# A change to a kernel

A Trainium2 kernel in raw Bass. Each change is traced through the code before it is run; then its result is given, and at the end why.

## The inputs

From the reference program:

~~~python
D_MODEL = 1024
BATCH = 1
SEQ = 512
DEPTH = 2
N_META = 16
EXPAND = 2
D_INNER = EXPAND * D_MODEL
N_A = DEPTH // 2
N_B = DEPTH - N_A
GLA_HEADS = 4
GLA_DK_TOTAL = D_INNER // 2
GLA_HEAD_K = GLA_DK_TOTAL // GLA_HEADS
GLA_HEAD_V = D_INNER // GLA_HEADS
GLA_GATE_RANK = 16
GLA_GATE_NORMALIZER = 16.0
GLA_CHUNK = 16
GLA_IN_COLS = 2 * GLA_DK_TOTAL + D_INNER + GLA_GATE_RANK + D_INNER
FOX_HEADS = 16
FOX_HEAD_DIM = D_INNER // FOX_HEADS
FOX_BLOCK = 128
FOX_IN_COLS = 2 * D_INNER
KV_COLS = 2 * D_INNER + FOX_HEADS
RMS_EPS = 1e-6
NEG_INF = -1e30
kernel_name = "gla_fox_yoco_meta_hybrid"
_drawn_inputs = setup_inputs
def setup_inputs(seed: int = 0) -> dict:
    key = jax.random.key(seed)
    ks = jax.random.split(key, 16)
    f32 = jnp.float32
    nrm = lambda k, shape, scale: jax.random.normal(k, shape, f32) * scale
    return {
        "x": nrm(ks[0], (BATCH, SEQ, D_MODEL), 1.0),
        "meta_tokens": nrm(ks[1], (N_META, D_MODEL), 1.0),
        "norm_g": 1.0 + nrm(ks[2], (DEPTH, D_MODEL), 0.02),
        "gla_w_in": nrm(ks[3], (N_A, D_MODEL, GLA_IN_COLS), D_MODEL ** -0.5),
        "gla_w_gate_up": nrm(ks[4], (N_A, GLA_GATE_RANK, GLA_DK_TOTAL), GLA_GATE_RANK ** -0.5),
        "gla_b_gate": nrm(ks[5], (N_A, GLA_DK_TOTAL), 0.02),
        "gla_head_norm_g": 1.0 + nrm(ks[6], (N_A, GLA_HEAD_V), 0.02),
        "gla_w_out": nrm(ks[7], (N_A, D_INNER, D_MODEL), 0.5 * D_INNER ** -0.5),
        "kv_norm_g": 1.0 + nrm(ks[8], (D_MODEL,), 0.02),
        "fox_w_kv": nrm(ks[9], (D_MODEL, KV_COLS), D_MODEL ** -0.5),
        "fox_b_forget": nrm(ks[10], (FOX_HEADS,), 0.02),
        "fox_w_in": nrm(ks[11], (N_B, D_MODEL, FOX_IN_COLS), D_MODEL ** -0.5),
        "fox_w_out": nrm(ks[12], (N_B, D_INNER, D_MODEL), 0.5 * D_INNER ** -0.5),
        "final_norm_g": 1.0 + nrm(ks[13], (D_MODEL,), 0.02),
    }
def setup_inputs(seed=0):
    import zlib
    import numpy as np
    out = dict(_drawn_inputs(seed))
    spreads = {}
    factors = {'norm_g': 4.274,
     'gla_b_gate': 8.0,
     'gla_head_norm_g': 8.0,
     'kv_norm_g': 8.0,
     'fox_b_forget': 8.0,
     'final_norm_g': 2.746}
    for name, (base, spread) in spreads.items():
        noise = np.random.default_rng([zlib.crc32(name.encode()), seed]).standard_normal(out[name].shape)
        drawn = base * np.exp(spread * noise) if base else spread * noise
        out[name] = __import__('jax').numpy.asarray(drawn.astype(out[name].dtype))
    for name, factor in factors.items():
        out[name] = (out[name] * factor).astype(out[name].dtype)
    return out
~~~

## The kernel

This version passes the check below. Parts that the changes do not touch are left out, as marked.

~~~python
import concourse.bass as bass
from concourse import mybir
from contextlib import ExitStack
F32 = mybir.dt.float32
F32R = mybir.dt.float32r
I32 = mybir.dt.int32
ALU = mybir.AluOpType
ACT = mybir.ActivationFunctionType
AX = mybir.AxisListType
P = 128
D_MODEL = 1024
D_INNER = 2 * D_MODEL
META = 16
SEQ = 512
T = META + SEQ
HALF = T // 2
KT = D_MODEL // P
BLK = 128
NBLK = SEQ // BLK
# ... lines 20 to 27 left out
FOX_HEADS = 16
FOX_Q_SCALE = (D_INNER // FOX_HEADS) ** -0.5
YT = D_INNER // P
EPS = 1e-6
LO_RING, HI_RING = 6, 4
# ... lines 33 to 35 left out
C_ONES = C_HEAD + FOX_HEADS
# ... lines 37 to 48 left out
KEYS = [META + BLK * (b + 1) for b in range(NBLK)]
SUB_AT = [sum(KEYS[:b]) for b in range(NBLK)]
SUB_ALL = sum(KEYS)
PR_W = [BLK * (b + 2) for b in range(NBLK - 1)] + [T]
# ... lines 53 to 59 left out
ROOTS = ["x", "h0", "h1", "h2", "h3", "x2"]
HS = SEQ // 2
VH = 4
S0, NS = 2, 12
WARM = 12
R_HI, R_MID, R_LO, R_ALL = 0, 32, 64, 64 + META
ROOT_AT, CUM_AT = 272, 432
def gla_strips(h):
    return [f"Q{h}0", f"Q{h}1", f"K{h}0", f"K{h}1", f"V{h}0", f"R{h}0", f"V{h}1", f"R{h}1", f"V{h}2", f"R{h}2", f"V{h}3", f"R{h}3"]
def gla_jobs(h):
    first = ["Q00", "Q01", "K00", "G00", "G01"] if h == 0 else [f"Q{h}0", f"G{h}1", f"Q{h}1", f"K{h}0"]
    return (first + [f"K{h}1", f"V{h}0", f"R{h}0", f"X{h}0", f"V{h}1", f"R{h}1", f"V{h}2", f"A{h}0", f"X{h}1", f"R{h}2",
                     f"A{h}1", f"X{h}2", f"V{h}3", f"A{h}2", f"X{h}3", f"R{h}3", f"A{h}3"] + ([f"G{h + 1}0"] if h + 1 < GLA_HEADS else []))
def strassen(h):
    return S0 <= h < NS
def fox_group(h):
# ... lines 76 to 82 stand in the diff
    ends = [] if group is None else [f"m{group}"]
    jobs += [f"a{h}"] + ends if strassen(h + 1) else ends + [f"q{h + 1}", f"a{h}"]
# ... lines 85 to 97 stand in the diff
_last = {}
for _job in JOBS:
    _area = None
    if _job[0] == "A" or _job in ("LOW", "G00", "G01"):
        PLACE[_job] = 4
    elif _job[0] == "a":
        PLACE[_job] = 7
    elif _job[0] == "u":
        PLACE[_job] = 8
    elif _job[0] in "XG" or _job in ("K00", "LOWF"):
        PLACE[_job] = 6
    elif _job[0] == "k":
        PLACE[_job] = 2
    elif _job[0] == "m":
        PLACE[_job], _area = (0, 0) if _job == "m0" else (3, 2)
    elif _job[0] == "q":
        PLACE[_job] = 0
    elif _job[0] == "r":
        PLACE[_job] = 1
    elif _job[0] == "w":
        PLACE[_job] = 2 - 2 * (int(_job[1:]) % 2)
    else:
        PLACE[_job] = 2 * (_slots % 2)
        _slots += 1
    _area = PLACE[_job] if _area is None else _area
# ... lines 123 to 129 stand in the diff
AT = {c: n for n, c in enumerate(LOADED)}
LOADS = [sum(CHUNKS[m][0] != "e" for m in range(n % LO_RING, n + 1, LO_RING)) for n in range(len(CHUNKS))]
PRODUCTS = (1, 5, 2, 6, 7, 4, 3)
def made(h, product):
    return len(PRODUCTS) * (h - S0) + PRODUCTS.index(product) + 1
OUTPUTS = ("11", "n5", "m", "22", "21", "12")
def output(h, name):
    return len(OUTPUTS) * (h - S0) + OUTPUTS.index(name) + 1
def span(j):
    return BLK * j, min(BLK, T - BLK * j)
def two(ap):
    return ap.rearrange("p (h n) -> p h n", h=2)
def program(nc, xT, consts, vecs, w_low, w_up, w_all, w_f, out, rows_out):
    with ExitStack() as c:
        def sb(name, shape, dt=F32, on=c):
            return on.enter_context(nc.sbuf_tensor(name, shape, dt))
# ... lines 146 to 157 left out
        with ExitStack() as one:
            y = sb("y", [P, YT, T], F32, one)
            raw = sb("raw", [P, LO_RING, CH], F32, one)
        y_lo = sb("y_lo", [P, YT, T], F32R)
        w_lo = sb("w_lo", [P, LO_RING, CH], F32R)
# ... lines 163 to 202 left out
        with ExitStack() as one:
# ... lines 204 to 206 left out
            with ExitStack() as two_:
# ... lines 208 to 211 left out
                with ExitStack() as three:
# ... lines 213 to 218 left out
                    cum_t = sb("cum_t", [P, NBLK, FOX_HEADS], F32, three)
# ... lines 220 to 223 left out
                    pr1 = sb("pr1", [P, PR_W[1]], F32, three)
# ... lines 225 to 231 left out
                    sb("f_rest", [P, 2 * KT * T - 2 * SEQ - 2 * T - VH * P - SUB_ALL - NBLK * FOX_HEADS - 2 * AF_ALL - PR_W[1] - 3 * NBLK - CH], F32, three)
# ... lines 233 to 236 left out
                    pr = [sb(f"pr{b}", [P, PR_W[b]], F32, three) if b != 1 else pr1 for b in range(NBLK)]
# ... lines 238 to 241 left out
        fb, f_a, f_t, f_u = (y[0:FOX_HEADS, i, :] for i in (15, 14, 13, 12))
# ... lines 243 to 246 left out
        t_rows = [[sub[:, 0:BANK], sub[:, BANK:2 * BANK]], [pr[2][:, 0:BANK], pr[3][:, 0:BANK]]]
# ... lines 248 to 285 left out
        sums = nc.dram_tensor("sums", (FOX_HEADS, T), F32, kind="Internal").ap()
        h_loaded = [sem(f"h_loaded{k}") for k in range(KT)]
        w_loaded = [sem(f"w_loaded{n}") for n in range(LO_RING)]
# ... lines 289 to 315 left out
        f_copied, f_sum, f_logit, f_act, f_min, f_log, f_cum, cum_done, cum_made, sums_kept, sub_made, pads = (
            sem(n) for n in ("f_copied", "f_sum", "f_logit", "f_act", "f_min", "f_log", "f_cum", "cum_done",
                             "cum_made", "sums_kept", "sub_made", "pads"))
# ... lines 319 to 329 left out
        def wait_slot(pe, job):
            b = BEFORE[job]
            if b is None:
# ... lines 333 to 336 left out
            elif b == "LOWF":
                pe.wait_ge(f_sum, 3)
            elif kind in "GQKVRXA":
# ... lines 340 to 342 left out
                elif kind == "Q":
                    pe.wait_ge(q_made, 2 * h + n + 1)
                elif kind == "K":
                    pe.wait_ge(k_made, 2 * h + n + 1)
                elif kind == "V":
                    pe.wait_ge(vt_made, 4 * h + n + 1)
                elif kind == "R":
                    pe.wait_ge(r_made, 4 * h + n + 1)
                elif kind == "X":
# ... lines 352 to 354 left out
            else:
# ... lines 356 to 358 left out
                elif kind == "w":
                    pe.wait_ge(o_made, n + 1)
                elif kind == "k":
                    pe.wait_ge(kf_made, n + 1)
                elif kind == "q":
                    pe.wait_ge(qlo_made, n + 1)
                elif kind == "m":
                    pe.wait_ge(end_sum, 3 * (n + 1))
                elif kind == "r":
# ... lines 368 to 370 left out
        def wait_chunk_used(eng, n):
            name = CHUNKS[n]
            if name[0] == "u":
                g, part = int(name[1]), int(name[2])
                if part < VH - 1:
                    eng.wait_ge(u_used, (VH - 1) * g + part + 1)
                else:
                    eng.wait_ge(job_done, JOB[f"u{g}"] + 1)
            elif name[0] in "rqe" and strassen(int(name[1:])):
                eng.wait_ge(prod_done, made(int(name[1:]), {"r": 2, "e": 3, "q": 4}[name[0]]))
            elif name[0] not in "Ww":
                eng.wait_ge(job_done, JOB[name] + 1)
            elif name[2] == "b":
# ... lines 384 to 390 left out
        def _(sp):
            def load(n):
                if n >= LO_RING:
                    wait_chunk_used(sp, n - LO_RING)
                sp.dma_start(raw[:, n % LO_RING, :], w_all[AT[CHUNKS[n]]]).then_inc(w_loaded[n % LO_RING], 16)
# ... lines 396 to 406 left out
            sp.dma_start(f_raw[:], w_f).then_inc(f_loaded, 16)
            sp.wait_ge(up_hi, 1)
            sp.wait_ge(g_stack_zeroed, 1)
            for r in (R_HI, R_MID):
                sp.dma_start(up_stack[r:r + RANK, :].bitcast(F32), up_h.bitcast(F32)).then_inc(up_stacked, 16)
            sp.wait_ge(up_lo, 1)
            sp.dma_start(up_stack[R_LO:R_LO + RANK, :].bitcast(F32), up_l.bitcast(F32)).then_inc(up_stacked, 16)
            def spread_sums(h):
                if h:
                    sp.wait_ge(biased, NBLK * h)
                else:
                    sp.wait_ge(f_cum, 1)
                    sp.dma_start(sums, fb).then_inc(sums_kept, 16)
                    sp.wait_ge(sums_kept, 16)
                for b in range(NBLK):
# ... lines 422 to 428 stand in the diff
            keep = {CHUNK[f"W{d + 1}b"] + LO_RING: d for d in range(1, KT - 1)}
            keep.update({CHUNK["W1b"] + LO_RING: 0, CHUNK["k0"] + LO_RING: KT - 1})
            for n in range(4, len(CHUNKS)):
                if n in spread:
                    spread_sums(spread[n])
                if n in keep:
                    d = keep[n]
                    sp.wait_ge(h_made, d + 1)
                    sp.dma_start(h_keep[:, d, :], hT[:, d, META:T]).then_inc(h_kept, 16)
                if n == CHUNK["w0b"] + LO_RING:
                    done(sp, f"a{FOX_HEADS - 1}")
                    for d in range(KT):
                        sp.dma_start(hT[:, d, META:T], h_keep[:, d, :]).then_inc(h_loaded[d], 16)
                if n in spill:
                    h = spill[n]
# ... lines 444 to 461 left out
        def _(pool):
            nc.gpsimd.memset(y_lo[0:R_ALL, 12:15, :].bitcast(F32), 0.0).then_inc(g_stack_zeroed, 1)
            pool.wait_ge(cst_loaded, 16)
            def mask_sums(h):
                for b in range(NBLK):
                    pool.wait_ge(sub_loaded[b], 16 * (h + 1))
                    diag = sub[:, SUB_AT[b] + KEYS[b] - BLK:SUB_AT[b] + KEYS[b]]
                    nc.gpsimd.tensor_tensor(diag, diag, above, ALU.add).then_inc(sub_made, 1)
            mask_sums(0)
            for h in range(FOX_HEADS):
                if h + 1 < FOX_HEADS:
                    mask_sums(h + 1)
        @block.scalar
        def _(act):
            def split(n):
# ... lines 477 to 481 left out
                else:
                    act.wait_ge(w_loaded[n % LO_RING], 16 * LOADS[n])
                    if name[0] == "q" and strassen(int(name[1:])):
# ... lines 485 to 487 left out
                nc.scalar.activation(w_hi[:, n % HI_RING, :], raw[:, n % LO_RING, :], ACT.Copy).then_inc(hi_made, 1)
            def ahead(name):
                split(CHUNK[name] + AHEAD)
            hi_next = [CHUNK[f"W{KT - 1}b"] + AHEAD + 1]
            def split_to(name):
                while hi_next[0] <= CHUNK[name]:
                    split(hi_next[0])
                    hi_next[0] += 1
# ... lines 496 to 604 left out
            def gla_square(h, v):
# ... lines 606 to 608 left out
                elif h:
# ... lines 610 to 710 left out
            H = FOX_HEADS
# ... lines 712 to 736 left out
            def end_groups_out(g):
                done(act, f"m{g}")
                for n, part in enumerate(end_groups(g)[1:]):
                    r = 32 * (n + 1)
                    nc.scalar.activation(part, bank(slot(f"m{g}"), 0, VH * P, r, r + META), ACT.Copy).then_inc(end_copied, 1)
# ... lines 742 to 757 left out
            def softmax(h):
                for b in range(NBLK):
# ... lines 760 to 762 left out
                    v = pr[b][:, 0:KEYS[b]]
                    nc.scalar.activation(v, v, ACT.Exp, scale=-1.0, bias=top[:, b:b + 1], accum_out=tot[:, b:b + 1]).then_inc(prob_made, 1)
            def scale_probs(h):
                for b in range(NBLK):
                    act.wait_ge(inv_made, NBLK * h + b + 1)
                    v = pr[b][:, 0:KEYS[b]]
                    nc.scalar.activation(v, v, ACT.Copy, scale=inv[:, b:b + 1]).then_inc(prob_scaled, 1)
            def fox_gate(h):
                if strassen(h):
# ... lines 772 to 796 left out
                    nc.scalar.activation(z_hi[:, i, :], y[:, i, 0:SEQ], ACT.Copy).then_inc(zhi_made, 1)
            done(act, "LOWF")
            x = slot("LOWF")
            for r, part in ((32, f_a), (64, f_t), (96, f_u)):
                nc.scalar.activation(two(part), psum[r:r + H, x * BANK:(x + 2) * BANK].rearrange("p (h n) -> p h n", h=2)[:, :, 0:HALF],
                                     ACT.Copy).then_inc(f_copied, 1)
            end_groups_out(0)
            split_to("u02")
            act.wait_ge(x2_normed, 1)
            nc.scalar.activation(x2h[:, 0:4, :], x2n[:, 0:4, :], ACT.Copy).then_inc(x2h_made, 1)
            act.wait_ge(f_logit, 1)
            nc.scalar.activation(f_t, fb, ACT.Abs, bias=vec[0:H, B_F:B_F + 1]).then_inc(f_act, 1)
            act.wait_ge(f_act, 1)
            nc.scalar.activation(f_t, f_t, ACT.Exp, scale=-1.0).then_inc(f_act, 1)
            keys_hi(0)
            act.wait_ge(f_act, 2)
# ... lines 813 to 824 stand in the diff
                nc.scalar.activation(t_hi[:, n], t_raw[:, n], ACT.Copy).then_inc(thi_made, 1)
            for h in range(H):
                g = fox_group(h)
                if h + 1 < H and strassen(h + 1):
                    n = h + 1
                    split_to(f"r{n}")
                    if n == S0:
                        sum_hi_first(n)
                    split_to(f"q{n}")
                    softmax(h)
                    scale_probs(h)
                    fox_gate(h)
                    split_to(f"e{n}")
                    keep_first(n)
                    keys_hi(n)
                    if g is None:
                        split_to(f"k{n + 1}")
                    probs_hi(h)
                    if g is None:
                        summed_queries_hi(n)
                        if strassen(n + 1):
                            split_to(f"r{n + 1}")
                            sum_hi_first(n + 1)
                    else:
                        split_to(f"u{g}1")
                        summed_queries_hi(n)
                        end_groups_out(g)
                        split_to(f"u{g}2")
                        end_values_hi(g)
                        split_to(f"u{g}3")
                        split_to(f"k{n + 1}")
                        split_to(f"r{n + 1}")
                        sum_hi_first(n + 1)
                        split_to(f"q{n + 1}")
                        fox_values_hi(g)
# ... lines 860 to 865 stand in the diff
                    z_high(8, 11)
                softmax(h)
# ... lines 868 to 873 stand in the diff
                    z_high(11, 12)
                fox_gate(h)
                if h + 1 < H:
                    keys_hi(h + 1)
                else:
                    split_to(CHUNKS[CHUNK["w0a"] + AHEAD])
                probs_hi(h)
                if h + 1 == H:
                    z_high(12, H - 1)
                if h == H - 2:
                    done(act, f"k{H - 1}")
                    z_high(0, 4)
                if h + 1 < H:
# ... lines 887 to 895 stand in the diff
                    end_values_hi(g)
                    split_to(f"r{h + 1}")
                    split_to(f"k{h + 2}")
                    fox_values_hi(g)
                    split_to(f"q{h + 2}")
                if h == H - 2:
                    z_high(4, 8)
            ahead("w0b")
            z_high(H - 1, H)
            for d in range(KT - 1):
                if d:
                    ahead(f"w{d}a")
                act.wait_ge(o_made, d + 1)
                if d >= 2:
                    act.wait_ge(acc_made, KT - 1 + max(1, d - 2))
# ... lines 911 to 937 left out
        def _(dve):
            def split(n):
# ... lines 940 to 943 left out
                if name[0] == "r" and strassen(int(name[1:])):
                    dve.wait_ge(sum_made, 4 * (int(name[1:]) - S0 + 1))
                nc.vector.tensor_tensor(w_lo[:, n % LO_RING, :], raw[:, n % LO_RING, :], w_hi[:, n % HI_RING, :].bitcast(F32),
                                        ALU.subtract).then_inc(lo_made, 1)
            def ahead(name):
                split(CHUNK[name] + AHEAD)
            lo_next = [CHUNK["u00"]]
            def split_to(name):
                while lo_next[0] <= CHUNK[name]:
                    split(lo_next[0])
                    lo_next[0] += 1
# ... lines 955 to 1114 left out
            def gla_out(h, v):
# ... lines 1116 to 1123 left out
                elif v > 1:
# ... lines 1125 to 1219 left out
            for d in range(KT):
# ... lines 1221 to 1228 left out
                elif d > 1:
# ... lines 1230 to 1240 left out
            H = FOX_HEADS
# ... lines 1242 to 1244 left out
            x = slot("LOWF")
            dve.wait_ge(f_copied, 1)
            tt(two(fb), halves(x, H), two(f_a), ALU.add, f_sum)
            for n, part in enumerate((f_t, f_u)):
                dve.wait_ge(f_copied, n + 2)
                dve.wait_ge(f_sum, n + 1)
                tt(fb, fb, part, ALU.add, f_sum)
            done(dve, "m0")
            split_to("u00")
            inverse("x2", rstd[:])
            def fox_key(h):
                done(dve, f"k{h}")
                if h:
                    dve.wait_ge(khi_made, h)
                    dve.wait_ge(klo_made, h)
                    if strassen(h - 1):
                        dve.wait_ge(qhi_made, h)
                        dve.wait_ge(qlo_made, h)
                nc.vector.scalar_tensor_tensor(two(fkf[:]), halves(slot(f"k{h}")), -FOX_Q_SCALE if strassen(h) else FOX_Q_SCALE, two(rstd[:]),
                                               op0=ALU.mult, op1=ALU.mult).then_inc(kf_made, 1)
            def keys_lo(h):
                dve.wait_ge(khi_made, h + 1)
                dve.wait_ge(kf_made, h + 1)
                tt(fk_lo[:], fkf[:], fk_hi[:].bitcast(F32), ALU.subtract, klo_made)
            def queries_lo(h):
                dve.wait_ge(qhi_made, h + 1)
                tt(fq_lo[:], bank(slot(f"q{h}")), fq_hi[:].bitcast(F32), ALU.subtract, qlo_made)
# ... lines 1272 to 1275 left out
            def weight_sums(h):
                i = h - S0
                r, q, e = (CHUNK[f"{x}{h}"] for x in "rqe")
                w11, w12 = raw[:, r % LO_RING, 0:CH // 2], raw[:, r % LO_RING, CH // 2:CH]
                w21, w22 = raw[:, q % LO_RING, 0:CH // 2], raw[:, q % LO_RING, CH // 2:CH]
                s2, s4 = raw[:, e % LO_RING, 0:CH // 2], raw[:, e % LO_RING, CH // 2:CH]
                for n in (r, q):
                    dve.wait_ge(w_loaded[n % LO_RING], 16 * LOADS[n])
# ... lines 1284 to 1288 left out
                wait_chunk_used(dve, e - LO_RING)
# ... lines 1290 to 1330 left out
            def fox_values_lo(g):
                for n, b in enumerate(U_ORDER):
                    dve.wait_ge(fvhi_made, NBLK * g + n + 1)
                    nc.vector.scalar_tensor_tensor(fv_lo[:, b, :], bank(4 + b), rtok[:, b:b + 1], fv_hi[:, b, :].bitcast(F32),
                                                   op0=ALU.mult, op1=ALU.subtract).then_inc(fvlo_made, 1)
            def scores(b):
                return (bank(7, 272, 416), bank(7, 0, 272), bank(6, 0, 400), halves(4))[b]
            def subtract_sums(h, b):
                n = KEYS[b]
# ... lines 1340 to 1343 left out
                o, off = pr[b][:, 0:n], sub[:, SUB_AT[b]:SUB_AT[b] + n]
# ... lines 1345 to 1347 left out
            def maximum(h, b):
# ... lines 1349 to 1351 left out
                nc.vector.tensor_reduce(top[:, b:b + 1], pr[b][:, 0:KEYS[b]], op=ALU.min, axis=AX.X).then_inc(max_made, 1)
# ... lines 1353 to 1366 left out
                        dve.wait_ge(prob_scaled, NBLK * h)
                    nc.vector.reciprocal(inv[:, b:b + 1], tot[:, b:b + 1]).then_inc(inv_made, 1)
            def probs_lo(h):
                if h:
                    done(dve, f"a{h - 1}")
                for n, (src, c0, c1, rows) in enumerate(((bank(4), 0, 512, P), (bank(5, 0, 416), 512, 928, P),
                                                         (bank(5, 416, 448, 0, META), 1376, 1408, META), (bank(6, 0, 448), 928, 1376, P))):
                    dve.wait_ge(ahi_made, 4 * h + n + (2 if n == 1 else 1))
                    lo = a_lo[:, c0:c1] if rows == P else a_hi[R_MID:R_MID + META, c0:c1]
                    tt(lo, src, a_hi[0:rows, c0:c1].bitcast(F32), ALU.subtract, alo_made)
            def fox_out(h):
                done(dve, f"a{h}")
                dve.wait_ge(fsilu_made, h + 1)
                tt(y_row(h), bank(slot(f"a{h}")), fsr(h), ALU.mult, fy_made)
            def z_low(n0, n1):
                for i in range(n0, n1):
# ... lines 1383 to 1389 stand in the diff
                   ALU.mult, x2_normed)
            x11, x12, x21, x22 = quarter(x2n, 0, 0), quarter(x2n, 0, 1), quarter(x2n, 1, 0), quarter(x2n, 1, 1)
            def token_sums(late):
                if not late:
                    dve.wait_ge(x2_normed, 2)
                    tt(t_raw[:, 0], x11, x12, ALU.subtract, t_made)
                    dve.wait_ge(t_made, 1)
                    nc.vector.scalar_tensor_tensor(t_raw[:, 1], t_raw[:, 0], -1.0, x22, op0=ALU.mult, op1=ALU.subtract).then_inc(t_made, 1)
                else:
                    dve.wait_ge(sums_kept, 16)
                    tt(t_raw[:, 2], x22, x12, ALU.subtract, t_made)
                    dve.wait_ge(t_made, 2)
                    nc.vector.scalar_tensor_tensor(t_raw[:, 3], t_raw[:, 1], -1.0, x21, op0=ALU.mult, op1=ALU.subtract).then_inc(t_made, 1)
            def token_sums_lo(n):
                dve.wait_ge(thi_made, n + 1)
                tt(t_lo[:, n], t_raw[:, n], t_hi[:, n].bitcast(F32), ALU.subtract, tlo_made)
            def norm_lo(n):
# ... lines 1407 to 1449 stand in the diff
                    n = h + 1
                    if h >= S0:
                        last_sum_of(h)
                        split_to(f"r{n}")
                    maxima(h)
                    split_to(f"r{n}")
                    if n == S0 or fox_group(h - 1) is None:
                        sum_lo_first(n)
                    if h + 1 == S0:
                        token_sums_lo(3)
                    probs_inverse(h)
                    fox_key(n)
                    split_to(f"q{n}")
                    keys_lo(n)
                    split_to(f"e{n}")
# ... lines 1465 to 1467 left out
                    if g is None:
# ... lines 1469 to 1471 left out
                        if strassen(h + 2):
                            weight_sums(h + 2)
                    else:
# ... lines 1475 to 1477 left out
                        split_to(f"u{g}0")
                        end_values_sum(g)
                        split_to(f"u{g}1")
                        end_values_lo(g)
                        split_to(f"u{g}2")
                        split_to(f"u{g}3")
                        weight_sums(h + 2)
                        split_to(f"k{n + 1}")
                        split_to(f"r{n + 1}")
                        sum_lo_first(n + 1)
                        split_to(f"q{n + 1}")
                        fox_values_lo(g)
                    continue
                if strassen(h):
                    last_sum_of(h)
# ... lines 1493 to 1511 stand in the diff
                    split_to(CHUNKS[CHUNK["w0a"] + AHEAD])
                probs_lo(h)
                if h + 1 == H:
                    z_low(12, H - 1)
                if h == H - 2:
                    z_low(0, 4)
                elif g is not None:
                    done(dve, f"m{g}")
                    split_to(f"u{g}1")
                elif S0 < h + 1 < H:
                    split_to(CHUNKS[CHUNK[f"q{h + 1}"] + AHEAD])
                if h + 1 < H:
                    queries_lo(h + 1)
                fox_out(h)
                if h == 0:
                    weight_sums(S0)
                if h == H - 2:
                    split_to(CHUNKS[CHUNK[f"q{h + 1}"] + AHEAD])
                if g is not None:
# ... lines 1531 to 1536 left out
                    fox_values_lo(g)
                    split_to(f"q{h + 2}")
                if h == H - 2:
                    z_low(4, 8)
            z_low(H - 1, H)
            ahead("w0b")
            for d in range(KT - 1):
# ... lines 1544 to 1551 left out
                elif d > 1:
# ... lines 1553 to 1596 left out
        def _(pe):
            def weights(name):
                n = CHUNK[name]
                pe.wait_ge(lo_made, n + 1)
                return w_hi[:, n % HI_RING, :].rearrange("p (k n) -> p k n", n=P), w_lo[:, n % LO_RING, :].rearrange("p (k n) -> p k n", n=P)
            def project(parts, w, x, ktiles, first, last, before=None):
                for k in ktiles:
                    if before is not None:
# ... lines 1605 to 1613 left out
            def strip(job, x, before=None):
                w = weights(job)
                wait_slot(pe, job)
                project(whole(job), w, x, range(KT), 0, KT - 1, before).then_inc(job_done, 1)
            def strip_late(job, x):
                w = weights(job)
                wait_slot(pe, job)
                project([(bank(slot(job)), 0, SEQ)], w, x, range(KT), 0, KT - 1).then_inc(job_done, 1)
# ... lines 1622 to 1632 left out
            def head_sum(h):
# ... lines 1634 to 1636 left out
                for n in range(2):
                    for part in range(2):
                        i = nc.tensor.matmul(halves(4)[:, n, :], ones_r[:], sum_parts[:, part, n * HALF:(n + 1) * HALF], start=part == 0, stop=part == 1)
# ... lines 1640 to 1661 left out
            def gla_scores(h):
# ... lines 1663 to 1673 left out
                def tile(j, u, kind, t):
# ... lines 1675 to 1678 left out
                    elif kind == "32":
# ... lines 1680 to 1748 left out
            strip("Q01", x1)
# ... lines 1750 to 1761 left out
            for h in range(GLA_HEADS):
                if h:
                    strip(f"Q{h}0", x1)
                    gate_logits(h, 1)
                    head_sum(h - 1)
                    strip(f"Q{h}1", x1)
                strip(f"K{h}0", x1, None if h else first_norm)
                strip(f"K{h}1", x1, None if h else first_gates)
                strip(f"V{h}0", x1)
                if h == 0:
                    pe.wait_ge(cst_loaded, 16)
                strip(f"R{h}0", x1)
                gla_transposed(h, 0)
                strip(f"V{h}1", x1)
                strip(f"R{h}1", x1)
                gla_scores(h)
                strip(f"V{h}2", x1)
                gla_attend(h, 0)
                gla_transposed(h, 1)
                strip(f"R{h}2", x1)
                gla_attend(h, 1)
                gla_transposed(h, 2)
                strip(f"V{h}3", x1)
                gla_attend(h, 2)
                gla_transposed(h, 3)
                strip(f"R{h}3", x1)
# ... lines 1788 to 1809 left out
            xk, xq = (zh[:], zl[:]), (x2h[:], x2l[:])
            w = weights("k0")
            wait_slot(pe, "k0")
            project(whole("k0"), w, xk, range(0, KT - 2), 0, KT - 1, lambda k: pe.wait_ge(zl_made, k + 1))
# ... lines 1814 to 1817 left out
            wait_slot(pe, "LOWF")
            low_rank("LOWF", f_w[:], range(KT)).then_inc(job_done, 1)
            def end_values(g):
# ... lines 1821 to 1823 left out
                for k in range(KT):
                    if k % 2 == 0:
                        n = CHUNK[f"u{g}{k // 2}"]
                        pe.wait_ge(w_loaded[n % LO_RING], 16 * LOADS[n])
                    r = 32 * (k % 4)
                    w = raw[:, CHUNK[f"u{g}{k // 2}"] % LO_RING, :].rearrange("p (k n) -> p k n", k=2)
# ... lines 1830 to 1832 left out
            project(whole("k0"), w, xk, range(KT - 2, KT), 0, KT - 1, lambda k: pe.wait_ge(zl_made, k + 1)).then_inc(job_done, 1)
            def sums_by_token():
                pe.wait_ge(f_cum, 1)
                pe.wait_ge(rtok_made, 4)
                for b in range(NBLK):
                    i = nc.tensor.transpose(bank(slot("m0") + 1, CUM_AT + FOX_HEADS * b, CUM_AT + FOX_HEADS * (b + 1)),
                                            fb[:, META + BLK * b:META + BLK * (b + 1)], ident[0:FOX_HEADS, 0:FOX_HEADS])
                i.then_inc(cum_done, 1)
            def fox_values(g):
                if g:
                    pe.wait_ge(alo_made, 4 * VH * g)
                else:
                    pe.wait_ge(f_sum, 3)
                    pe.wait_ge(rooted, len(ROOTS))
                for part in range(VH):
                    n = CHUNK[f"u{g}{part}"]
                    pe.wait_ge(lo_made, n + 1)
                    w = [m.rearrange("p (k n) -> p k n", k=2) for m in (w_hi[:, n % HI_RING, :], w_lo[:, n % LO_RING, :])]
# ... lines 1851 to 1857 stand in the diff
                            if g and k == 0 and b == NBLK - 1:
                                pe.wait_ge(fy_made, VH * g)
                            for a, p in ((0, 0), (0, 1), (1, 0)):
                                i = nc.tensor.matmul(bank(4 + b), xk[a][:, k, b * BLK:(b + 1) * BLK], w[p][:, k % 2, :], start=k == a == p == 0,
                                                     stop=k == KT - 1 and a == 1)
                    if part < VH - 1:
# ... lines 1864 to 1869 stand in the diff
            def fox_scores(h):
                pe.wait_ge(klo_made, h + 1)
                pe.wait_ge(qlo_made, h + 1)
                if h:
                    pe.wait_ge(alo_made, 4 * h)
                    pe.wait_ge(fy_made, h)
                for b in range(NBLK):
                    if h % VH == 0:
                        pe.wait_ge(fvlo_made, NBLK * (h // VH) + (1, 1, 2, 4)[b])
                    bk, c0 = S_AT[b]
                    n = KEYS[b]
                    cols = slice(b * BLK, (b + 1) * BLK)
                    parts = [(bank(bk, c0, c0 + n), 0, n)] if b < NBLK - 1 else [(bank(4, 0, HALF), 0, HALF), (bank(5, 0, HALF), HALF, T)]
                    for o, k0, k1 in parts:
                        nc.tensor.matmul(o, fq_hi[:, cols], fk_hi[:, k0:k1], start=True, stop=False)
                        nc.tensor.matmul(o, fq_hi[:, cols], fk_lo[:, k0:k1], start=False, stop=False)
                        i = nc.tensor.matmul(o, fq_lo[:, cols], fk_hi[:, k0:k1], start=False, stop=True)
                    i.then_inc(score_done, 1)
            def transpose_probs(h):
                if h == 0:
                    pe.wait_ge(pads, NBLK - 1)
                pe.wait_ge(prob_scaled, NBLK * (h + 1))
                for j in range(NBLK):
                    bk, c0 = PT_AT[j]
                    c0 += 32 if j else 0
                    for b in range(j, NBLK):
                        nc.tensor.transpose(bank(bk, c0, c0 + BLK), pr[b][:, BLK * j:BLK * j + BLK], ident)
                        c0 += BLK
                for j in range(1, NBLK + 1):
                    bk, c0 = PT_AT[j]
                    rows = BLK if j < NBLK else META
                    i = nc.tensor.transpose(bank(bk, c0, c0 + 32, 0, rows), pr[j - 1][96:P, BLK * j:BLK * j + rows], ident[96:P, 96:P])
# ... lines 1902 to 1917 left out
            H = FOX_HEADS
# ... lines 1919 to 1924 left out
            def late_part(job, ktiles):
                w = weights(job)
                return project([(bank(slot(job)), 0, SEQ)], w, xq, ktiles, 0, KT - 1)
            def product(o, w, k0, x):
                for k in range(KT // 2):
                    for a, b in PARTS:
                        i = nc.tensor.matmul(o, w[a][:, k0 + k, :], x[b][:, k, :], start=k == a == b == 0, stop=k == KT // 2 - 1 and a == 1)
                i.then_inc(prod_done, 1)
            x11, x12, x21, x22 = ([quarter(x, k, t) for x in xq] for k in range(2) for t in range(2))
            mt1, mt2, t3, t4 = ([t_hi[:, n], t_lo[:, n]] for n in range(4))
            s1w = [m[:].rearrange("p (k n) -> p k n", n=P) for m in (s1_hi, s1_lo)]
            def key_part(h, ktiles):
                return project(whole(f"k{h}"), weights(f"k{h}"), xk, ktiles, 0, KT - 1)
# ... lines 1938 to 1956 left out
                product(bank(0, HS, SEQ), w, 0, t3)
                pe.wait_ge(kf_made, h + 1)
                product(bank(2, 0, HS), w, 4, t4)
            def last_product(h):
                pe.wait_ge(out_made, output(h, "22"))
                product(bank(0, 0, HS), weights(f"e{h}"), 4, x22)
            for h in range(H):
                n = 4 if h % VH == 0 else 0 if strassen(h) else 2
                if h == 0:
                    pe.wait_ge(rtok_made, 4)
                    pe.wait_ge(cum_made, 1)
                if strassen(h):
                    pe.wait_ge(out_made, output(h, "21"))
                    wait_slot(pe, f"k{h + 1}")
                    if n:
# ... lines 1972 to 1983 stand in the diff
                        out_late(0, "a", range(0, 8), z_ready).then_inc(half_done, 1)
                last = fox_group(h) is not None
                if h + 1 < H and strassen(h + 1):
                    first_products(h + 1)
                    transpose_probs(h)
                    middle_products(h + 1)
                    pe.wait_ge(out_made, output(h + 1, "11"))
                    fox_attend(h)
                    if last:
                        end_values(fox_group(h))
                    last_product(h + 1)
                    if last:
                        fox_values(fox_group(h))
                    continue
                if strassen(h):
                    pe.wait_ge(out_made, output(h, "12"))
                transpose_probs(h)
# ... lines 2001 to 2007 stand in the diff
                    out_late(1, "a", range(0, 8)).then_inc(half_done, 1)
                fox_attend(h)
                if last:
                    fox_values((h + 1) // VH)
            out_late(0, "b", range(12, 15), z_ready)
            out_late(1, "b", range(8, 12))
            out_late(0, "b", range(15, 16), z_ready).then_inc(job_done, 1)
            out_late(1, "b", range(12, 16)).then_inc(job_done, 1)
            for d in range(2, KT - 1):
                wait_slot(pe, f"w{d}")
                out_late(d, "a", range(0, 8)).then_inc(half_done, 1)
                out_late(d, "b", range(8, 16)).then_inc(job_done, 1)
            def last_part(half, part, ktiles):
                w = weights(f"w{KT - 1}{part}")
                return project([(bank(slot(f"w{KT - 1}") + half, 0, HS), half * HS, half * HS + HS)], w, zs, ktiles, 0, 15)
# ... lines 2023 to 2056 left out
def kernel(x, meta_tokens, norm_g, gla_w_in, gla_w_gate_up, gla_b_gate, gla_head_norm_g, gla_w_out, kv_norm_g,
# ... lines 2058 to 2065 left out
    def strip(w, c0, n=P):
        return w[:, c0:c0 + n].reshape(KT, P, n).transpose(1, 0, 2).reshape(P, KT * n)
    def rows(w, r0, nk, c0, n):
        return w[r0:r0 + nk * P, c0:c0 + n].reshape(nk, P, n).transpose(1, 0, 2).reshape(P, nk * n)
# ... lines 2070 to 2073 left out
    chunks = []
    for name in LOADED:
        n = int("".join(x for x in name if x.isdigit()))
        if name[0] in "Ww":
            half_rows = name[-1] == "b"
            chunks.append(rows(wo1 if name[0] == "W" else wo2, CH * half_rows, KT, n * P, P))
        elif name[0] in "QKVR":
            h, t = int(name[1]), int(name[2])
            base, per_head = {"Q": (0, CT), "K": (o_k, CT), "V": (o_v, VT), "R": (o_r, VT)}[name[0]]
            chunks.append(strip(w1, base + (h * per_head + t) * P))
        elif name[0] == "u":
            g, part = int(name[1]), int(name[2])
            chunks.append(rows(wkv, 2 * part * P, 2, D_INNER + g * VH * P, VH * P))
        else:
            w, base = {"k": (wkv, 0), "q": (w2, 0), "r": (w2, D_INNER)}[name[0]]
            chunks.append(strip(w, base + n * P))
# ... lines 2090 to 2094 left out
    vec[0:FOX_HEADS, B_F] = arr(fox_b_forget)
# ... lines 2096 to 2102 left out
    for h in range(FOX_HEADS):
# ... lines 2104 to 2106 left out
    ins = {
# ... lines 2108 to 2110 left out
        "w_low": strip(w1, o_low, RANK).reshape(P, KT, RANK),
        "w_up_": arr(gla_w_gate_up)[0],
        "w_all": np.stack(chunks),
        "w_f": strip(wkv, 2 * D_INNER, FOX_HEADS).reshape(P, KT, RANK),
# ... lines 2115 to 2124 left out
~~~

## The check

Each version is built for the chip and then run in the instruction-level simulator with its race detector on. The run must end, and the outputs must be finite and agree with the reference within bounds. A version can fail by a data race, a semaphore race, a deadlock, NaN or inf, wrong values, a read of memory that it has not written, or a refusal by the build. The simulator fills memory that was never written with NaN and refuses most reads of bytes that still belong to an earlier tile. The race detector takes semaphore waits and drains, with what follows from them, as order. Queue order serves between TensorE's matmuls and transposes, except in the row-tile case below; on another engine it does not order a compute instruction's write after an earlier compute instruction's read, whatever the distance. It also counts as data races, when nothing orders them, two engines on one PSUM bank and 32-partition quadrant, reads included; two matmuls from different row tiles of one tiling mode into one bank and quadrant; and two Pool instructions in which different Q7 cores both read or both write the same 16 partitions, the cores being counted from each operand's start partition. A wait on an engine's compute instruction covers its earlier compute instructions. Most reads of SBUF or PSUM bytes last written under another tensor's name are refused, padding included.

## Change 1, to the kernel above

~~~diff
--- before.py
+++ after.py
@@ -76,7 +76,9 @@
     return (h + 1) // VH if h + 1 < FOX_HEADS and (h + 1) % VH == 0 else None
 def fox_step(h):
     group = fox_group(h)
-    jobs = [] if strassen(h) else [f"r{h}"]
+    if h == 0:
+        return ["r0", "q1", "r1", "a0"]
+    jobs = [] if h <= 1 or strassen(h) else [f"r{h}"]
     if h + 1 == FOX_HEADS:
         return jobs + [f"a{h}"]
     jobs += [f"k{h + 1}"]
@@ -85,13 +87,15 @@
     return jobs + ([] if group is None else [f"u{group}"])
 def fox_chunks(h):
     group = fox_group(h)
-    chunks = [] if strassen(h) else [f"r{h}"]
+    if h == 0:
+        return ["r0", "q1", "r1"]
+    chunks = [] if h <= 1 or strassen(h) else [f"r{h}"]
     if h + 1 < FOX_HEADS:
         chunks += [f"k{h + 1}"]
         chunks += [f"r{h + 1}", f"q{h + 1}", f"e{h + 1}"] if strassen(h + 1) else [f"q{h + 1}"]
     return chunks + ([] if group is None else [f"u{group}{c}" for c in range(VH)])
 JOBS = (["LOW"] + [j for h in range(GLA_HEADS) for j in gla_jobs(h)] + [f"W{d}" for d in range(KT)]
-        + ["LOWF", "m0", "k0", "u0", "q0"] + [j for h in range(FOX_HEADS) for j in fox_step(h)] + [f"w{d}" for d in range(KT)])
+        + ["LOWF", "m0", "k0", "u0", "k1", "q0"] + [j for h in range(FOX_HEADS) for j in fox_step(h)] + [f"w{d}" for d in range(KT)])
 JOB = {j: n for n, j in enumerate(JOBS)}
 PLACE, BEFORE = {}, {}
 _slots = 0
@@ -123,7 +127,7 @@
     BEFORE[_job] = _last.get(_area)
     _last[_area] = _job
 CHUNKS = ([c for h in range(GLA_HEADS) for c in gla_strips(h)] + [f"W{d}{half}" for d in range(KT) for half in "ab"]
-          + ["k0", "u00", "u01", "u02", "u03", "q0"] + [x for h in range(FOX_HEADS) for x in fox_chunks(h)]
+          + ["k0", "u00", "u01", "u02", "u03", "k1", "q0"] + [x for h in range(FOX_HEADS) for x in fox_chunks(h)]
           + [f"w{d}{half}" for d in range(KT) for half in "ab"])
 CHUNK = {c: n for n, c in enumerate(CHUNKS)}
 LOADED = [c for c in CHUNKS if c[0] != "e"]
@@ -422,7 +426,7 @@
                     n = KEYS[b]
                     sp.dma_start(sub[:, SUB_AT[b]:SUB_AT[b] + n], sums[h:h + 1, 0:n].to_broadcast([P, n])).then_inc(sub_loaded[b], 16)
             spread = {CHUNK["u01"] + LO_RING: 0}
-            spread.update({CHUNK[f"k{h}"] + LO_RING: h for h in range(1, FOX_HEADS)})
+            spread.update({CHUNK[f"k{h}" if h > 1 else "q1"] + LO_RING: h for h in range(1, FOX_HEADS)})
             spill = {CHUNK["r1"] + LO_RING: 0}
             spill.update({CHUNK[f"q{h + 1}"] + LO_RING: h for h in range(1, NS - 1)})
             back = {CHUNK[f"e{NS - 1}"] + LO_RING + 1 + h // 2: h for h in range(0, NS - 1, 2)}
@@ -813,12 +817,11 @@
             nc.scalar.activation(f_t, f_t, ACT.Ln, bias=1.0).then_inc(f_act, 1)
             act.wait_ge(x2_normed, 2)
             nc.scalar.activation(x2h[:, 4:8, :], x2n[:, 4:8, :], ACT.Copy).then_inc(x2h_made, 1)
-            split_to("u03")
+            split_to("k1")
             end_values_hi(0)
-            split_to("q0")
             split_to("r0")
-            split_to("k1")
             fox_values_hi(0)
+            split_to("q1")
             queries_hi(0)
             act.wait_ge(t_made, 4)
             for n in range(4):
@@ -860,6 +863,8 @@
                     continue
                 if strassen(h):
                     split_to(f"q{h + 1}")
+                elif h == 0:
+                    split_to("r1")
                 else:
                     split_to(CHUNKS[CHUNK[f"r{h}"] + AHEAD])
                 if h + 1 == H:
@@ -868,6 +873,8 @@
                 scale_probs(h)
                 if g is not None:
                     split_to(f"u{g}0")
+                elif h == 0:
+                    split_to("k2")
                 elif h + 1 < H:
                     split_to(CHUNKS[CHUNK[f"k{h + 1}"] + AHEAD])
                 else:
@@ -887,9 +894,11 @@
                     if g is not None:
                         split_to(f"u{g}1")
                         end_groups_out(g)
-                    else:
+                    elif h:
                         split_to(CHUNKS[CHUNK[f"q{h + 1}"] + AHEAD])
                     queries_hi(h + 1)
+                    if h == 0:
+                        split_to("r2")
                 if g is not None:
                     split_to(f"u{g}2")
                     split_to(f"u{g}3")
@@ -1383,7 +1392,6 @@
                     dve.wait_ge(zhi_made, i + 1)
                     tt(z_lo[:, i, :], y[:, i, 0:SEQ], z_hi[:, i, :].bitcast(F32), ALU.subtract, zlo_made)
             dve.wait_ge(rstd_made, 6)
-            fox_key(0)
             def norm(n):
                 dve.wait_ge(x2g_made, KT)
                 tt(x2n[:, 4 * n:4 * n + 4, :], x2g[:, 4 * n:4 * n + 4, :], rstd[:, META:T].rearrange("p (a n) -> p a n", a=1).to_broadcast([P, 4, SEQ]),
@@ -1407,43 +1415,44 @@
                 dve.wait_ge(x2h_made, n + 1)
                 dve.wait_ge(x2_normed, n + 1)
                 tt(x2l[:, 4 * n:4 * n + 4, :], x2n[:, 4 * n:4 * n + 4, :], x2h[:, 4 * n:4 * n + 4, :].bitcast(F32), ALU.subtract, x2l_made)
+            split_to("u01")
             dve.wait_ge(f_sum, 3)
             tt(fb, fb, rstd[0:H, :], ALU.mult, f_logit)
+            fox_key(0)
             norm(0)
-            split_to("u01")
             dve.wait_ge(f_logit, 1)
             dve.wait_ge(f_act, 1)
             nc.vector.tensor_scalar(fb, fb, vec[0:H, B_F:B_F + 1], 0.0, ALU.add, ALU.min).then_inc(f_min, 1)
+            split_to("u02")
             norm(1)
-            keys_lo(0)
-            for b in range(NBLK - 1):
-                nc.vector.memset(pr[b][:, KEYS[b]:PR_W[b]], 0.0).then_inc(pads, 1)
             dve.wait_ge(f_act, 3)
             dve.wait_ge(f_min, 1)
             tt(f_t, fb, f_t, ALU.subtract, f_log)
             dve.wait_ge(f_log, 1)
             nc.vector.tensor_tensor_scan(fb, ones[0:H, 0:1].to_broadcast([H, T]), f_t, 0.0, ALU.mult, ALU.add).then_inc(f_cum, 1)
+            split_to("u03")
             x = slot("m0") + 1
             dve.wait_ge(rtok_done, 1)
             nc.vector.tensor_copy(rtok[:, 0:NBLK], bank(x, ROOT_AT, ROOT_AT + NBLK * 32).rearrange("p (b n) -> p b n", n=32)[:, :, 0]).then_inc(rtok_made, 1)
             nc.vector.tensor_copy(rtok[0:META, NBLK:NBLK + 1], bank(x, ROOT_AT + 128, ROOT_AT + 129, 0, META)).then_inc(rtok_made, 1)
-            split_to("u02")
+            split_to("k1")
             norm_lo(0)
             end_values_sum(0)
+            norm_lo(1)
+            split_to("q0")
+            keys_lo(0)
+            for b in range(NBLK - 1):
+                nc.vector.memset(pr[b][:, KEYS[b]:PR_W[b]], 0.0).then_inc(pads, 1)
             dve.wait_ge(cum_done, 1)
             nc.vector.tensor_copy(cum_t[:].rearrange("p b h -> p (b h)"), bank(x, CUM_AT, CUM_AT + NBLK * H)).then_inc(cum_made, 1)
-            split_to("u03")
-            norm_lo(1)
             dve.wait_ge(rtok_made, 4)
             end_values_lo(0)
-            split_to("q0")
+            fox_values_lo(0)
+            split_to("r0")
             token_sums(False)
-            split_to("r0")
+            queries_lo(0)
             token_sums(True)
-            fox_values_lo(0)
-            split_to("k1")
-            queries_lo(0)
-            token_sums_lo(0)
+            split_to("q1")
             for h in range(H):
                 g = fox_group(h)
                 if h + 1 < H and strassen(h + 1):
@@ -1493,19 +1502,23 @@
                 maxima(h)
                 if strassen(h):
                     split_to(f"q{h + 1}")
+                elif h == 0:
+                    split_to("r1")
                 elif h + 1 < H:
                     split_to(CHUNKS[CHUNK[f"r{h}"] + AHEAD])
                 probs_inverse(h)
                 if h + 1 == H:
                     z_low(8, 11)
                 if h + 1 < H:
-                    if g is None:
+                    if h == 0:
+                        split_to("k2")
+                    elif g is None:
                         split_to(CHUNKS[CHUNK[f"k{h + 1}"] + AHEAD])
                     fox_key(h + 1)
                     keys_lo(h + 1)
                     if h == 0:
-                        token_sums_lo(1)
-                        token_sums_lo(2)
+                        for i in range(3):
+                            token_sums_lo(i)
                 else:
                     split_to(CHUNKS[CHUNK[f"r{h}"] + AHEAD])
                     z_low(11, 12)
@@ -1851,7 +1864,7 @@
                     if g == 0 and part == 1:
                         pe.wait_ge(rstd_made, 6)
                         rstd_by_token(slot("m0") + 1)
-                    if g == 0 and part == 2:
+                    if g == 0 and part == 3:
                         sums_by_token()
                     for k in (2 * part, 2 * part + 1):
                         for b in range(NBLK):
@@ -1864,6 +1877,7 @@
                         i.then_inc(u_used, 1)
                 i.then_inc(job_done, 1)
             fox_values(0)
+            strip("k1", xk)
             pe.wait_ge(x2l_made, 2)
             strip_late("q0", xq)
             S_AT = [(7, 272), (7, 0), (6, 0), (4, 0)]
@@ -1972,12 +1986,17 @@
                         key_part(h + 1, range(0, n))
                     fox_scores(h)
                     key_part(h + 1, range(n, KT)).then_inc(job_done, 1)
+                elif h == 1:
+                    fox_scores(1)
+                    strip("k2", xk)
                 else:
                     wait_slot(pe, f"r{h}")
                     late_part(f"r{h}", range(0, n))
                     fox_scores(h)
                     late_part(f"r{h}", range(n, KT)).then_inc(job_done, 1)
-                    if h + 1 < H:
+                    if h == 0:
+                        strip_late("q1", xq)
+                    elif h + 1 < H:
                         strip(f"k{h + 1}", xk)
                     else:
                         wait_slot(pe, "w0")
@@ -2001,7 +2020,7 @@
                 if last:
                     end_values((h + 1) // VH)
                 if h + 1 < H:
-                    strip_late(f"q{h + 1}", xq)
+                    strip_late(f"q{h + 1}" if h else "r1", xq)
                 else:
                     out_late(0, "b", range(8, 12), z_ready)
                     wait_slot(pe, "w1")
~~~

### Trace

1. Hunks in order.
- `fox_step`, `fox_chunks`, `JOBS`, `CHUNKS`: k1 moves ahead of q0, and r1 moves into step 0. This touches ring slots.
- SP: head 1's `spread` key becomes q1.
- ACT: the prologue splits change order, and loop step 0 gets explicit targets r1, k2, r2.
- DVE: `fox_key(0)`, `keys_lo(0)`, pads, `norm_lo(1)`, the `cum_t` copy, `fox_values_lo(0)` and token sums are reordered. `token_sums_lo(0)` moves into step 0.
- PE: `sums_by_token` moves from part 2 to part 3, `strip("k1", xk)` follows `fox_values(0)`, q1 precedes the transposes, r1 follows them, and step 1 has only scores and k2.

2. Does the job count match PE order? JOBS now reads LOWF, m0, k0, u0, k1, q0, r0, q1, r1, a0, k2, a1. PE issues u0 in `fox_values(0)`, then k1 and q0. At h=0 it issues r0, `strip_late("q1")`, the transposes, `strip_late(... else "r1")` and a0. At h=1 it issues scores, k2, then the Strassen branch and a1. The orders agree, and the total is unchanged, so every later `done` value holds. Step 15 still gives r15, a15.

3. Indices, with k0 at C: u00..u03 = C+1..C+4, k1 = C+5, q0 = C+6, r0 = C+7, q1 = C+8, r1 = C+9, k2 = C+10, r2 = C+11, q2 = C+12, e2 = C+13, k3 = C+14. From r1 on nothing moved. `np.stack(chunks)` follows LOADED, so the host data moves with the names.

4. PSUM slots. k1 lies in banks 2 and 3, and BEFORE is k0, so PE waits `kf_made` 1. `fox_key(0)` supplies that after reading k0. q0 in bank 0 still follows m0, and q1 waits `qlo_made` 1. k2 waits `kf_made` 2, from `fox_key(1)` in DVE step 0. r1 in bank 1 follows r0; the exact wait for kind "r" is left out, but its supplier can only be the gate of head 0, which ACT issues before `keys_hi(1)` and which needs r0 only.

5. Bank 1 also holds the `rtok` and `CUM_AT` columns. Can `sums_by_token` collide with the DVE reads of `rtok`? It waits `rtok_made` 4, which covers the two printed copies. The other two increments are in left-out lines. The DVE copy of `cum_t` waits `cum_done`, and PE's r0 waits `cum_made` 1. Bank 1 is ordered.

6. Is there a cycle in the prologue? PE part 0 needs lo of u00. Part 1 needs lo of u01, now split before `f_logit`. Part 2 needs lo of u02, split before `norm(1)`. Part 3 needs lo of u03, `f_cum` and `rtok_made` 4. DVE reaches `f_cum` using ACT's Abs, Exp and Ln. Those need `f_logit`, `x2_normed` 1 and `kf_made` 1 for `keys_hi(0)`, and all are issued by DVE before its `f_act` waits. Then split u03 reuses k0's hi slot. ACT's split k1 reuses u00's hi slot, free after part 0.

7. DVE then runs `norm_lo(0)`, `end_values_sum(0)`, `norm_lo(1)` and split q0. q0's hi waits on ACT `end_values_hi(0)` and on u01's release, and neither needs part 3. `cum_done` comes from part 3, which needs nothing later from DVE unless an unseen `rtok_made` increment does. The passing code had PE need that count of 4 at part 2, with `end_values_sum(0)` two calls after split u02; the same call still precedes `cum_done`. ACT splits r0 into u02's hi slot, free after part 2. The chain moves.

8. Then `fox_values_lo(0)` needs ACT `fox_values_hi(0)`, which needs u0. DVE splits r0 afterwards, and PE's first r0 part waits for it. DVE's `queries_lo(0)` needs `queries_hi(0)`, behind ACT's split q1. q1 uses u03's hi slot (u0 done). Its load follows `spread_sums(0)` at C+8, which needs `f_cum`. ACT waits `t_made` 4, and DVE reaches `token_sums(True)` right after `queries_lo(0)`. No cycle.

9. `token_sums(True)` guards `sums_kept`; if `t_raw` overlaps `fb`, PE's transposes of `fb` must be done too. DVE has already waited `cum_done`, so that write is ordered.

10. Step 0 by hand. Split r1 reuses k1's hi slot and u02's raw slot. Split k2 reuses q0's and u03's. r2 loads after k1 is done and q2 after q0 is done. ACT's r2 split takes r0's hi slot. `weight_sums(2)` waits on C+13-6 = C+7, now r0, done after its scores. `spread[C+14]` waits `biased` 4, from step 0 alone. C+15 waits r1, and C+16 starts head 2. The spread keys do not collide.

11. The strongest suspicion: `done(dve, "k1")` used to imply that `fox_scores(0)` had finished, and now it does not. Can `keys_hi(1)` overwrite `fk_hi` under PE? ACT runs `softmax(0)` first, behind the four maxima of head 0. Those maxima must follow `score_done`, and a wait on a TensorE instruction covers earlier ones. DVE passes `maxima(0)` before `keys_lo(1)`. Both `fk` writes are ordered without k1, and the `fq` writes come later still.

12. The same question for r1. Its completion used to follow PE's `wait_ge(fy_made, 1)`; now it precedes a0. Could `fox_gate(1)` overwrite a gate buffer that `fox_out(0)` reads? ACT runs `softmax(1)` before it. That needs maxima of head 1, hence `fox_scores(1)`, which waits `fy_made` 1. Ordered.

13. `fox_scores(1)` now has no r1 matmuls before it. It waits `klo_made` 2, `qlo_made` 2, `alo_made` 4 and `fy_made` 1, all issued in step 0. `strip("k2")` has its lo from step 0. r2's lo comes after `maxima(1)` and needs `sum_made` from `weight_sums(2)` at the end of step 0.

14. `token_sums_lo(0)` now reads `t_raw[:, 0]` beside indices 1 and 2, which were already read at this place. `tlo_made` keeps its order 0 to 3. The placement of `t_raw`, `t_lo` and `x2l` is left out, so an overlap cannot be tested. `pads` is needed only at `transpose_probs(0)`, and the memsets come before that.

15. Weighing: job, chunk and ring arithmetic agree, no cycle appears, and arithmetic on data is unchanged. The riskiest new access is the write of `fk_hi` for head 1 after an early k1, closed by `softmax(h)` standing before `keys_hi(h + 1)`. What remains is hidden aliasing. The forecast is a pass.

Verdict before the run: it passes the check (chance of passing: 85 in 100).

### Result

The version passed the check. It also gave the right result on a Trainium2 chip.

## Why change 1 passed

A near version deadlocked:

~~~text
DeadlockException: Deadlock detected!
simulate(): machine quiescent with 20 timeline(s) still parked — deadlock:
  core 0 I-1474: parked on SemWait { wait: SyncWait { sync_type: semaphore, id: 239, ant_name: Some("end_sum"), wait_mode: sem_ge_imm, wait_value: Some(3), wait_reg: None }, receive_overhead_ns: 8 }
  core 0 I-238: parked on SemWait { wait: SyncWait { sync_type: semaphore, id: 126, ant_name: Some("job_done"), wait_mode: sem_ge_imm, wait_value: Some(102), wait_reg: None }, receive_overhead_ns: 0 }
[cut]
~~~

From that version to this one:

~~~diff
--- before.py
+++ after.py
@@ -818,5 +818,5 @@
             act.wait_ge(x2_normed, 2)
             nc.scalar.activation(x2h[:, 4:8, :], x2n[:, 4:8, :], ACT.Copy).then_inc(x2h_made, 1)
-            split_to("u03")
+            split_to("k1")
             end_values_hi(0)
             split_to("r0")
~~~

The prologue is where this change could most easily lock. k1's chunk now sits between u03 and q0, and DVE runs `split_to("k1")` before `norm_lo(0)` and `end_values_sum(0)`. DVE's low part subtracts `w_hi`, so it needs ACT's high part of k1 first. Here ACT runs `split_to("k1")` before `end_values_hi(0)`. The hi slot it reuses is that of u00, which PE frees with `u_used` in `fox_values(0)`, before anything that hangs on `end_sum`. DVE can therefore go on to `end_values_sum(0)`.

The near version stopped ACT at `split_to("u03")`. The high part of k1 then came only from `split_to("r0")`, behind `end_values_hi(0)`. ACT waited for the end sums, while DVE waited in split k1 for ACT. The message shows I-1474 parked on `end_sum` at 3, likely ACT in `end_values_hi(0)`. I-238 waits for `job_done` 102. JOBS puts k1 at index 101, so that is k1's completion, likely SP's wait before loading r2 into k1's raw slot. PE cannot finish k1 without its low part.

The rule comes from the code: a high split must not stand behind an ACT wait whose supplier on DVE stands behind the matching low split. ScalarE and VectorE queues are strict FIFO by the Trainium skill, so neither can step past. The result on the chip was also right.

The trace in hindsight. The forecast was right. Steps 6 and 7 decided it: they walk the prologue as a chain and place split k1 on u00's hi slot. They never state the pair that matters, ACT's `split_to("k1")` before `end_values_hi(0)` against DVE's `split_to("k1")` before `end_values_sum(0)`; that order was assumed rather than tested. Step 4's supplier for r1's slot, step 7's remaining `rtok_made` increments and step 14's placement of `t_raw`, `t_lo` and `x2l` rested on left-out lines. The pass settles that no deadlock or flagged race came from them in the simulated run. The trace named no second fault.

To carry over. When a weight chunk is moved earlier in a prologue with high parts on one engine and low parts on another, check for each low split that its high split is issued before any wait fed by what follows that low split.
